# A change to a kernel

A Trainium2 kernel in Tile. Each change is traced through the code before it is run; then its result is given, and at the end why.

## The inputs

From the reference program:

~~~python
D_MODEL = 1024
BATCH = 1
SEQ = 2048
DEPTH = 1
D_PLE = 256
GRID_W = 64
D_NA = D_MODEL // 2
NA_HEADS = 8
NA_HEAD_DIM = D_NA // NA_HEADS
NA_WIN_H = 8
NA_WIN_W = 16
NA_QBLOCK_W = 16
NA_KBLOCK_W = 32
NA_BIAS_H = 2 * NA_WIN_H - 1
NA_BIAS_W = 2 * NA_WIN_W - 1
D_ML = D_MODEL - D_NA
ML_HEADS = 4
ML_HEAD_DIM = D_ML // ML_HEADS
ML_CONV = 5
ML_CHUNK = 128
N_GATES = 4 * ML_HEADS
D_IN = 3 * D_NA + 4 * D_ML + N_GATES
D_MIX = D_NA + D_ML
N_GROUPS = 4
EXPERTS_PER_GROUP = 8
N_EXPERTS = N_GROUPS * EXPERTS_PER_GROUP
TOP_K = 2
D_EXPERT = 512
MOE_BLOCK = 128
EPS = 1e-6
NEG_INF = -1e30
kernel_name = 'hybrid_na2d_mlstm_hmoe_encoder'
_drawn_inputs = setup_inputs
def setup_inputs(seed: int = 0) -> dict:
    key = jax.random.key(seed)
    ks = jax.random.split(key, 26)
    f32 = jnp.float32
    def nrm(k, shape, scale):
        return jax.random.normal(k, shape, f32) * scale
    def gain(k, shape):
        return 1.0 + nrm(k, shape, 0.02)
    f_bias = jnp.linspace(3.0, 6.0, ML_HEADS, dtype=f32)
    b_gate = jnp.concatenate([
        nrm(ks[2], (DEPTH, ML_HEADS), 0.1),
        f_bias + nrm(ks[3], (DEPTH, ML_HEADS), 0.1),
        nrm(ks[4], (DEPTH, ML_HEADS), 0.1),
        f_bias + nrm(ks[5], (DEPTH, ML_HEADS), 0.1)], axis=-1)
    return {
        'x': nrm(ks[0], (BATCH, SEQ, D_MODEL), 1.0),
        'p': nrm(ks[1], (DEPTH, BATCH, SEQ, D_PLE), 1.0),
        'w_in': nrm(ks[6], (DEPTH, D_MODEL, D_IN), D_MODEL ** -0.5),
        'b_gate': b_gate,
        'conv_w': nrm(ks[7], (DEPTH, ML_CONV, 2 * D_ML), ML_CONV ** -0.5),
        'conv_b': nrm(ks[8], (DEPTH, 2 * D_ML), 0.02),
        'rpb': nrm(ks[9], (DEPTH, NA_HEADS, NA_BIAS_H, NA_BIAS_W), 0.1),
        'g_na': gain(ks[10], (DEPTH, D_NA)),
        'g_ml': gain(ks[11], (DEPTH, D_ML)),
        'w_out': nrm(ks[12], (DEPTH, D_MIX, D_MODEL), D_MIX ** -0.5),
        'g_mix': gain(ks[13], (DEPTH, D_MODEL)),
        'g_moe': gain(ks[14], (DEPTH, D_MODEL)),
        'w_route_group': nrm(ks[15], (DEPTH, D_MODEL, N_GROUPS), D_MODEL ** -0.5),
        'b_route_group': nrm(ks[16], (DEPTH, N_GROUPS), 0.01),
        'w_route_expert': nrm(ks[17], (DEPTH, D_MODEL, N_EXPERTS), D_MODEL ** -0.5),
        'b_route_expert': nrm(ks[18], (DEPTH, N_EXPERTS), 0.01),
        'w_exp_gate': nrm(ks[19], (DEPTH, N_EXPERTS, D_MODEL, D_EXPERT), D_MODEL ** -0.5),
        'w_exp_up': nrm(ks[20], (DEPTH, N_EXPERTS, D_MODEL, D_EXPERT), D_MODEL ** -0.5),
        'w_exp_down': nrm(ks[21], (DEPTH, N_EXPERTS, D_EXPERT, D_MODEL), D_EXPERT ** -0.5),
        'g_ple': gain(ks[22], (DEPTH, D_MODEL)),
        'w_ple': nrm(ks[23], (DEPTH, D_PLE, D_MODEL), D_PLE ** -0.5),
        'w_ple_gate': nrm(ks[24], (DEPTH, D_MODEL, D_MODEL), D_MODEL ** -0.5),
        'g_final': gain(ks[25], (D_MODEL,)),
    }
def setup_inputs(seed=0):
    import zlib
    import numpy as np
    out = dict(_drawn_inputs(seed))
    spreads = {}
    factors = {'conv_b': 5.146,
     'g_na': 8.677,
     'g_ml': 16.028,
     'b_route_group': 29.642,
     'b_route_expert': 15.853,
     'g_ple': 64.0,
     'g_final': 7.855,
     'g_moe': 4.965}
    for name, (base, spread) in spreads.items():
        noise = np.random.default_rng([zlib.crc32(name.encode()), seed]).standard_normal(out[name].shape)
        drawn = base * np.exp(spread * noise) if base else spread * noise
        out[name] = jnp.asarray(drawn.astype(out[name].dtype))
    for name, factor in factors.items():
        out[name] = (out[name] * factor).astype(out[name].dtype)
    return out
~~~

## The kernel

This version passes the check below. Parts that the changes do not touch are left out, as marked.

~~~python
import math
from contextlib import ExitStack
import concourse.bass as bass
import concourse.tile as tile
from concourse import mybir
from concourse._compat import with_exitstack
F32 = mybir.dt.float32
R32 = mybir.dt.float32r
BF16 = mybir.dt.bfloat16
I32 = mybir.dt.int32
AF = mybir.ActivationFunctionType
OP = mybir.AluOpType
AX = mybir.AxisListType
PSUM = bass.MemoryType.PSUM
DRAM = bass.MemoryType.DRAM
S = 2048
D = 1024
EPS = 1e-6
NEG = -1e30
CONV = 5
def bcast_rows(ap, n, parts=128, off=0):
    return bass.AP(tensor=ap.tensor, offset=ap.offset + off, ap=[[0, parts], [1, n]])
# ... lines 23 to 29 left out
):
# ... lines 31 to 34 left out
    dpool = ctx.enter_context(tc.tile_pool(name="scratch", bufs=1, space=DRAM))
    cpool = ctx.enter_context(tc.tile_pool(name="consts", bufs=1))
    q_s = dpool.tile([8, 128, S], F32, name="q_s")
    kh_s = dpool.tile([8, 64, S], F32, name="kh_s")
    kl_s = dpool.tile([8, 64, S], F32, name="kl_s")
    v_s = dpool.tile([S, 512], F32, name="v_s")
    qk_s = dpool.tile([1024, S], F32, name="qk_s")
    vm_s = dpool.tile([S, 512], F32, name="vm_s")
    so_s = dpool.tile([S, 512], F32, name="so_s")
    N2, N3 = 10, 3
    T1, T2 = 2.5, 3.0
    NPL = 10
    NB = 32 + N2 + N3
    NOV = 27
    CAPS = (1, N3, 6, N2, 26)
    NT = NB + NOV
    y_s = dpool.tile([2 * S + NT * 128, D], F32, name="y_s")
    ji = cpool.tile([128, 128], I32, name="ji")
    nc.gpsimd.iota(ji, pattern=[[1, 128]], base=0, channel_multiplier=-1)
    ident = cpool.tile([128, 128], F32, name="ident")
    nc.vector.tensor_scalar(ident, ji, 0.0, None, op0=OP.is_equal)
    pair = cpool.tile([128, 64], F32, name="pair")
    for i in (0, 64):
        nc.vector.tensor_copy(pair[i:i + 64], ident[i:i + 64, i:i + 64])
    bg = cpool.tile([128, 16], F32, name="bg")
    nc.sync.dma_start(bg, bcast_rows(b_gate, 16))
    g_i = cpool.tile([128, 2, 4, 16], F32, name="g_i")
    g_f = cpool.tile([128, 2, 4, 16], F32, name="g_f")
    def tok(c):
        return slice(c * 128, c * 128 + 128)
    def rsqrt(pool, ss, n, w):
        v = pool.tile([128, w], F32, name="rs_v")
        nc.vector.tensor_scalar(v, ss, -0.5 / n, -0.5 * EPS, op0=OP.mult, op1=OP.add)
        ri = pool.tile([128, w], I32, name="rs_i")
        nc.vector.tensor_scalar(ri, v.bitcast(I32), 0x7fffffff, 1, op0=OP.bitwise_and, op1=OP.logical_shift_right)
        nc.vector.tensor_scalar(ri, ri, -1, 0x5f3759df - (1 << 22), op0=OP.mult, op1=OP.add)
        r = pool.tile([128, w], F32, name="rs_r")
        t = pool.tile([128, w], F32, name="rs_t")
        y = ri.bitcast(F32)
        for _ in range(3):
            if w == 1:
                nc.vector.scalar_tensor_tensor(t, y, v, y, op0=OP.mult, op1=OP.mult)
            else:
                nc.vector.tensor_tensor(t, y, y, op=OP.mult)
                nc.vector.tensor_tensor(t, t, v, op=OP.mult)
            nc.vector.scalar_tensor_tensor(r, t, 1.5, y, op0=OP.add, op1=OP.mult)
            y = r
        return r
    def rms_scale(pool, src, n, sq):
        ss = pool.tile([128, 1], F32, name="ss")
        nc.scalar.activation(sq, src, AF.Square, accum_out=ss)
        return rsqrt(pool, ss, n, 1)
    def split(hi, lo, src, sc=1.0):
        nc.scalar.activation(hi, src, AF.Copy, scale=sc)
        if isinstance(sc, float) and sc == 1.0:
            return nc.vector.tensor_tensor(lo, src, hi.bitcast(F32), op=OP.subtract)
        else:
            return nc.vector.scalar_tensor_tensor(lo, src, sc, hi.bitcast(F32), op0=OP.mult, op1=OP.subtract)
    def sb(stack, name, bufs, side=None):
        return stack.enter_context(tc.tile_pool(name=name, bufs=bufs, side=side, reuse_waits="tile"))
    def psb(stack, name, bufs, side=None):
        return stack.enter_context(tc.tile_pool(name=name, bufs=bufs, space=PSUM, side=side, reuse_waits="tile"))
    RW = 1088
    rp_s = dpool.tile([8, 128, RW], F32, name="rp_s")
    yn_s = dpool.tile([S, 512], F32, name="yn_s")
    nm_s = dpool.tile([128, 128], F32, name="nm_s")
    wi_s = dpool.tile([128, 128], F32, name="wi_s")
    kn_s = dpool.tile([S, 512], F32, name="kn_s")
    cb_s = dpool.tile([16, 128, 516], F32, name="cb_s")
    h_s = dpool.tile([S, D], F32, name="h_s")
    t_s = dpool.tile([S, D], F32, name="t_s")
    ple_s = dpool.tile([S, D], F32, name="ple_s")
    KC0 = (0, 8, 24, 32)
    CT = (0, 1, 1, 2)
    RB = ((0, 0, 12, 0), (8, 4, 16, -4), (16, 12, 16, -4), (24, 20, 12, -4))
    u_c = cpool.tile([128, 8, 16], F32, name="u_c")
    ws_c = cpool.tile([128, 8, 16], F32, name="ws_c")
    gd_c = cpool.tile([128, 8, 16], F32, name="gd_c")
    dcb = cpool.tile([128, 8, 16], F32, name="dcb")
    rev = cpool.tile([128, 128], F32, name="rev")
    ones = cpool.tile([128, 128], F32, name="ones")
    def gate_prep(gp, gps):
        j2 = gp.tile([128, 128], I32, name="j2", tag="g_b")
        nc.gpsimd.iota(j2, pattern=[[1, 128]], base=-127, channel_multiplier=1)
        nc.vector.tensor_scalar(rev, j2, 0.0, None, op0=OP.is_equal)
        nc.vector.memset(ones, 1.0)
        def T(nm, tag=None):
            return gp.tile([128, 128], F32, name=nm, tag=tag or nm)
        def P(shape):
            return gps.tile(shape, F32, name="gps", tag="mm")
        def local(src, nm):
            ps = P([128, 128])
            v = src.rearrange("p d h c -> p (d h c)")
            nc.tensor.matmul(ps[0:64], v[:, 0:64], ident, start=True, stop=True)
            nc.tensor.matmul(ps[64:128], v[:, 64:128], rev, start=True, stop=True)
            t = T(nm)
            nc.vector.tensor_copy(t, ps)
            return t
# ... lines 133 to 144 left out
        pl = T("g_p")
# ... lines 146 to 148 left out
        nc.vector.scalar_tensor_tensor(pl, pl, 1.0, z, op0=OP.add, op1=OP.mult)
# ... lines 150 to 155 left out
        cm = gp.tile([128, 1], F32, name="g_cm")
# ... lines 157 to 163 left out
        row = gp.tile([1, 2, 8, 16], F32, name="g_row")
        nc.vector.tensor_copy(row.rearrange("p a b c -> p a (b c)"), pr)
        mrow = gp.tile([1, 8, 17], F32, name="g_mr")
# ... lines 167 to 169 left out
        mp_ = gp.tile([1, 8, 16], F32, name="g_mp")
# ... lines 171 to 175 left out
        mc = gp.tile([128, 1], F32, name="g_mc")
        nc.vector.tensor_copy(mc, pc)
        M = T("g_M", "g_e")
        nc.vector.tensor_tensor_scan(M, u, u, mc, OP.max, OP.max)
        nm = T("g_nm", "g_z")
        nc.vector.tensor_scalar(nm, M, -1.0, None, op0=OP.mult)
        wi = T("g_wi", "g_w2")
        nc.scalar.activation(wi, nm, AF.Exp, bias=mc)
# ... lines 184 to 195 left out
        def turned(src):
            ps = P([128, 128])
            nc.tensor.transpose(ps, src, ident)
            t = gp.tile([128, 128], F32, name="g_t", bufs=2)
            nc.vector.tensor_copy(t, ps)
            return t
        for src, dst in ((u, u_c), (ws, ws_c), (gd, gd_c)):
# ... lines 203 to 209 left out
        for src, dst in ((nm, nm_s), (wi, wi_s)):
# ... lines 211 to 216 left out
    def na_phase(wk, psc):
        v_r = v_s.rearrange("(r c) d -> r c d", c=64)
        qhs, kls = [], []
        for i in range(2):
            qhs.append(wk.tile([128, 512], R32, name=f"qh{i}", bufs=1))
            kls.append(wk.tile([128, 1280], R32, name=f"kl{i}", bufs=1))
# ... lines 223 to 226 left out
        def prep(u):
# ... lines 228 to 232 left out
            if h % 4 == 0 and j == 0:
                vL = []
                for rg in range(5):
                    r_ = K0 + 4 * rg
                    vL.append([])
                    for cb in range(4):
                        t = wk.tile([128, 256], F32, name="vL", tag="vL", bufs=20)
# ... lines 240 to 243 left out
            if h % 4 == 0:
                cur["o"] = dict(cur["o"])
                cur["o"][j] = wk.tile([128, 4, 256], F32, name="o_all", bufs=2)
            if j == 0:
                kd = wk.tile([128, 1280], R32, name="kd")
# ... lines 249 to 254 left out
                bt = wk.tile([128, 528], F32, name="bt")
# ... lines 256 to 259 left out
            qt = wk.tile([128, 512], R32, name="qt")
# ... lines 261 to 263 left out
            mn = wk.tile([128, 4], F32, name="mn", bufs=3)
            sm = wk.tile([128, 4], F32, name="sm", bufs=3)
            return cur["k"] + (cur["v"], cur["o"][j], qt, qh, mn, sm)
        def score(u, cb, t):
# ... lines 268 to 274 left out
            sc = psc.tile([128, 512], F32, name="sc")
# ... lines 276 to 279 left out
            pt = wk.tile([128, 512], F32, name="pt", tag="pt", bufs=3)
# ... lines 281 to 286 left out
        def turn_p(u, cb, pt):
            pr, hg, h, j = units[u]
            nch = RB[pr * 2 + j][2] // 4
            tp = psc.tile([128, 4, 128], F32, name="tp")
            for c in range(nch):
                nc.tensor.transpose(tp[:, c, :], pt[:, c * 128:(c + 1) * 128], ident)
            pT = wk.tile([128, 4, 128], F32, name="pT")
            if cb % 2:
                nc.vector.tensor_copy(pT[:, :nch, :], tp[:, :nch, :])
            else:
                nc.scalar.activation(pT[:, :nch, :], tp[:, :nch, :], AF.Copy)
            return pT
        def weigh_v(u, cb, pT, t, po):
# ... lines 300 to 308 left out
            if cb == 3:
                rs = wk.tile([128, 4, 1], F32, name="rs")
# ... lines 311 to 314 left out
        def steps():
            T = {0: prep(0)}
            P, Q, O = {}, {}, {}
            n = len(units) * 4
            for i in range(n + 2):
# ... lines 320 to 328 left out
                if 2 <= i:
                    u, cb = divmod(i - 2, 4)
                    if cb == 0:
                        O[u] = psc.tile([128, 4, 64], F32, name="po", bufs=1)
# ... lines 333 to 335 left out
        def finish(o_all, r0, hg):
            ss = wk.tile([128, 4, 4], F32, name="ss_o")
            for cp in range(2):
                sq = wk.tile([128, 8, 64], F32, name="sq_o", tag="pt", bufs=3)
# ... lines 340 to 351 left out
    def load_vm(pool, c, n):
        v1 = pool.tile([128, 4, 129], F32, name="v1", bufs=n)
        nc.sync.dma_start(v1[:, :, 0:128], vm_s[tok(c), :].rearrange("p (h e) -> p h e", h=4))
        nc.vector.memset(v1[:, :, 128:129], 1.0)
        return v1
    def load_kn(pool, c, n):
        kn = pool.tile([128, 4, 128], F32, name="kn", bufs=n)
        nc.sync.dma_start(kn, kn_s[tok(c), :].rearrange("p (h e) -> p h e", h=4))
        return kn
    def new_state(psp, tag, d, cc, C, Cn, kn, vw, hps=(0, 1)):
        for hp in hps:
            st = psp.tile([128, 2, 129], F32, name="st", tag=tag)
            for j in range(2):
                h = hp * 2 + j
                nc.tensor.matmul(st[:, j, :], kn[:, h, :], vw[:, h, :], start=True, stop=True)
            for j in range(2):
                h = hp * 2 + j
                nc.vector.scalar_tensor_tensor(Cn[:, h, :], C[:, h, :], dcb[:, d * 4 + h, cc:cc + 1], st[:, j, :],
                                               op0=OP.mult, op1=OP.add)
    def state(pool, n):
        return pool.tile([128, 4, 129], F32, name="Cn", tag="C", bufs=n)
    def zero_state(pool, n):
        C = state(pool, n)
        nc.vector.memset(C, 0.0)
        return C
    def backward(pool, psp, tag):
        C = zero_state(pool, 2)
        kn = load_kn(pool, 15, 2)
        for c in range(15, -1, -1):
            nc.gpsimd.dma_start(cb_s[c], C.rearrange("p h e -> p (h e)"))
            if c:
# ... lines 383 to 385 left out
                vw = pool.tile([128, 4, 129], F32, name="vw", bufs=1)
# ... lines 387 to 393 left out
    FILL = 8 * 512
    def drain(g):
        for _ in g:
            pass
    def pull(g, n=1):
        for _ in range(n):
            if next(g, self_) is self_:
                return False
        return True
# ... lines 403 to 405 left out
    with ExitStack() as ph:
# ... lines 407 to 409 left out
        gml = epool.tile([128, 512], F32, name="gml", bufs=1)
        cw = epool.tile([128, CONV, 8], F32, name="cw", bufs=1)
        cb_ = epool.tile([128, 8], F32, name="cb_", bufs=1)
        tail = epool.tile([128, 8, 4], F32, name="tail", bufs=1)
        wpools = []
        def load_w(c0, w, sc=1.0):
            wpool = wpools[-1]
            pieces = []
            for k0 in range(0, 8, 2):
                raw = wpool.tile([128, 2, w], F32, name="w_raw", tag="w_raw", bufs=3)
                nc.sync.dma_start(raw, w_in[k0 * 128:(k0 + 2) * 128, c0:c0 + w].rearrange("(k p) c -> p k c", p=128))
                hi = wpool.tile([128, 2, w], R32, name="w_hi", tag="w_hi")
                lo = wpool.tile([128, 2, w], R32, name="w_lo", tag="w_lo")
                split(hi, lo, raw, sc)
                pieces.append((hi, lo))
            return pieces
        aT = {}
        def norm_tile(xpool, ptp, b, t):
            if t == 0:
                aT[b] = tuple(apool.tile([128, 8, 512], R32, name=n_, tag=n_) for n_ in ("a_hi", "a_lo"))
            hi, lo = aT[b]
            r0 = b * 512 + t * 128
            xt = xpool.tile([128, D], F32, name="xt", bufs=3)
            nc.sync.dma_start(xt, x[r0:r0 + 128, :])
            xn = xpool.tile([128, D], F32, name="xn")
# ... lines 435 to 438 left out
            for k0 in (0, 4):
                tp = ptp.tile([128, 4, 128], F32, name="tp")
# ... lines 441 to 443 left out
        def norm_block(xpool, ptp, b):
            for t in range(4):
                norm_tile(xpool, ptp, b, t)
        def group(ps, pairs):
            n = len(pairs)
            cols, c = 0, ps.shape[1]
            for i, (l_, r_) in enumerate(pairs):
                nc.tensor.matmul(ps, l_, r_, start=(i == 0), stop=(i == n - 1))
                cols += c
                if cols >= FILL and i < n - 1:
                    cols = 0
                    yield
        def col_group(W, ct, b):
            hi, lo = aT[b]
            ps = pmm.tile([128, 512], F32, name="mm")
            sl = slice(ct * 128, ct * 128 + 128)
            pairs = []
            for k in range(8):
                wh, wl = (w_[:, k % 2, sl] for w_ in W[k // 2])
                pairs += [(wh, hi[:, k, :]), (wh, lo[:, k, :]), (wl, hi[:, k, :])]
            yield from group(ps, pairs)
            return ps
        def row_group(W, w, b, t):
            hi, lo = aT[b]
            ps = pmm.tile([128, 512], F32, name="mm")
            sl = slice(t * 128, t * 128 + 128)
            pairs = []
            for k in range(8):
                wh, wl = (w_[:, k % 2, :w] for w_ in W[k // 2])
                pairs += [(hi[:, k, sl], wh), (hi[:, k, sl], wl), (lo[:, k, sl], wh)]
            yield from group(ps[:, :w], pairs)
            return ps
        def do_qk(W, u, b, pool, is_k):
            for ct in range(2):
                h0 = u * 4 + ct * 2
                ps = yield from col_group(W, ct, b)
                eh = pool.tile([128, 512], R32, name="eh")
                el = pool.tile([128, 512], R32, name="el")
# ... lines 482 to 494 left out
        def do_v(W, u, b, ts=range(4)):
            for t in ts:
                ps = yield from row_group(W, 256, b, t)
                ev = epool.tile([128, 512], F32, name="ev")
                nc.scalar.activation(ev[:, :256], ps[:, :256], AF.Copy)
                r0 = b * 512 + t * 128
                nc.scalar.dma_start(v_s[r0:r0 + 128, u * 256:u * 256 + 256], ev[:, :256])
                yield
        def do_vog(W, u, b, ts=range(4)):
            c0 = u * 260
            for t in ts:
                ps = yield from row_group(W, 260, b, t)
                ev = epool.tile([128, 512], F32, name="ev")
# ... lines 508 to 527 left out
        def natural_k(left=0):
            while len(held) > left:
                h, t0, n, acc = held.pop(0)
                for j0 in (0, 512):
# ... lines 532 to 535 left out
                    tp = pmm.tile([128, 4, 128], F32, name="mm")
                    kt = epool.tile([128, 4, 128], F32, name="ev")
# ... lines 538 to 549 left out
        def do_mqk(W, u, b):
            for ct in range(2):
                c = u * 2 + ct
                z = epool.tile([128, 520], F32, name="z")
# ... lines 554 to 567 left out
                acc = epool.tile([128, 520], F32, name="acc", bufs=3)
# ... lines 569 to 582 left out
        with ExitStack() as p0:
# ... lines 584 to 586 left out
            gm = xpool.tile([128, D], F32, name="gm", bufs=1)
            def unit(kind, u):
                if kind == "q":
                    return load_w(u * 256, 256, 0.125), lambda W, b: do_qk(W, u, b, xpool, False)
                if kind == "k":
                    return load_w(512 + u * 256, 256), lambda W, b: do_qk(W, u, b, xpool, True)
                if kind == "v":
                    return load_w(1024 + u * 256, 256), lambda W, b: do_v(W, u, b)
                if kind == "g":
                    return load_w(2560 + u * 260, 260), lambda W, b: do_vog(W, u, b)
                return load_w(1536 + u * 256, 256), lambda W, b: do_mqk(W, u, b)
            def run(units, blocks):
                us = [unit(*u) for u in units]
                for b in blocks:
                    for W, f in us:
                        drain(f(W, b))
            def late(units, blocks):
                us = [unit(*units[0])]
                for i in range(len(units)):
                    if i + 1 < len(units):
                        us.append(unit(*units[i + 1]))
                    W, f = us[i]
                    for b in blocks:
                        yield from f(W, b)
# ... lines 611 to 634 left out
            rt = xpool.tile([8, 26, 32], F32, name="xt", bufs=3)
# ... lines 636 to 682 left out
    w1 = cpool.tile([128, 16], F32, name="w1")
    w2 = cpool.tile([128, 16], F32, name="w2")
    lcs = ExitStack()
    lc = sb(lcs, "l_c", 1)
    with ExitStack() as ph:
# ... lines 688 to 690 left out
        io = lc.tile([128, 128], F32, name="io")
        nc.gpsimd.iota(io, pattern=[[1, 128]], base=0, channel_multiplier=0, allow_small_or_imprecise_dtypes=True)
        oh1 = lc.tile([128, 16, 32], F32, name="oh1")
        oh2 = lc.tile([128, 16, 32], F32, name="oh2")
        logit = lc.tile([128, 16, 36], F32, name="logit")
        mk = []
        for d, op in ((0, OP.is_lt), (1, OP.is_gt)):
            m = lc.tile([128, 1, 128], F32, name=f"mk{d}")
            nc.vector.tensor_scalar(m[:, 0, :], ji, 0.0, NEG, op0=op, op1=OP.mult)
            mk.append(m.to_broadcast([128, 4, 128]))
        gmo = lc.tile([128, D], F32, name="gmo")
        nc.sync.dma_start(gmo, bcast_rows(g_moe, D))
        wr = lc.tile([128, 8, 36], F32, name="wr")
        nc.sync.dma_start(wr[:, :, 0:4], w_route_group[0].rearrange("(k p) g -> p k g", p=128))
        nc.sync.dma_start(wr[:, :, 4:36], w_route_expert[0].rearrange("(k p) g -> p k g", p=128))
        gnc = lc.tile([128, 4], F32, name="gnc")
        nc.sync.dma_start(gnc, g_na.rearrange("o (k p) -> p (o k)", p=128))
        gmc = lc.tile([128, 8], F32, name="gmc")
# ... lines 709 to 711 left out
        def weigh(d, cc, v1):
            vw = lw.tile([128, 4, 129], F32, name="vw")
            wv = ws_c[:, d * 4:d * 4 + 4, cc:cc + 1]
            nc.gpsimd.tensor_tensor(vw, v1, wv.to_broadcast([128, 4, 129]), op=OP.mult)
            return vw
        def scores(c):
            qT = lw.tile([128, 4, 128], F32, name="qT")
            nc.sync.dma_start(qT, qv[:, 0:4, tok(c)])
            kT = lw.tile([128, 4, 128], F32, name="kT")
            nc.sync.dma_start(kT, qv[:, 4:8, tok(c)])
            qk = pqk.tile([128, 4, 128], F32, name="qk")
# ... lines 723 to 725 left out
            for d in range(2):
                cc = c if d == 0 else 15 - c
                bc = lw.tile([128, 4, 128], F32, name="bc")
                nc.sync.dma_start(bc, bass.AP(tensor=nm_s.tensor, offset=nm_s.offset + (d * 64 + cc) * 128,
                                              ap=[[0, 128], [2048, 4], [1, 128]]))
                qw = lw.tile([128, 4, 128], F32, name="qw", bufs=4)
                nc.sync.dma_start(qw, bass.AP(tensor=wi_s.tensor, offset=wi_s.offset + (d * 64 + cc) * 128,
                                              ap=[[0, 128], [2048, 4], [1, 128]]))
                nc.gpsimd.tensor_tensor(bc, bc, mk[d], op=OP.add)
                nc.gpsimd.tensor_tensor(qw, qw, qT, op=OP.mult)
                E = lw.tile([128, 4, 128], F32, name="E", bufs=4)
                for h in range(4):
# ... lines 738 to 741 left out
        def sides(c):
            v1 = load_vm(lw, c, 3)
            Cb = lw.tile([128, 4, 129], F32, name="Cb")
            nc.sync.dma_start(Cb, cb_s[c].rearrange("p (h e) -> p h e", h=4))
            kn = load_kn(lw, c, 3)
            so = lw.tile([128, 4, 128], F32, name="so")
            nc.sync.dma_start(so, so_s[tok(c), :].rearrange("p (h e) -> p h e", h=4))
            return v1, Cb, kn, so
# ... lines 750 to 760 left out
        def load_wo(k0, k1):
            for k in range(k0, k1):
                raw = lw.tile([128, D], F32, name="wo_raw", tag=("tn", "hx")[k % 2], bufs=2)
                nc.sync.dma_start(raw, w_out[0, k * 128:(k + 1) * 128, :])
                hi = wopool.tile([128, D], R32, name="wo_hi", bufs=8)
                lo = wopool.tile([128, D], R32, name="wo_lo", bufs=8)
                split(hi, lo, raw, gnc[:, k:k + 1] if k < 4 else 1.0)
                his.append(hi)
                los.append(lo)
        pnd = psb(ph, "l_nd", 2)
        pmm = psb(ph, "l_mm", 3)
        def mix(c, d, hf, Eq, v1, Cd):
            cc = c if d == 0 else 15 - c
            E, qw = Eq
            dn = lw.tile([128, 4], F32, name="dn")
            for hp_ in range(2):
                nd = pnd.tile([128, 2, 129], F32, name="nd", tag="nd")
# ... lines 778 to 794 left out
        def head_norm(hf, so):
            ss = lw.tile([128, 4], F32, name="ss_m")
            sq = lw.tile([128, 128], F32, name="sq_m", bufs=1)
            for h in range(4):
                nc.scalar.activation(sq, hf[:, h, :], AF.Square, accum_out=ss[:, h:h + 1])
            r = rsqrt(lw, ss, 128, 4)
            for h in range(4):
                nc.vector.scalar_tensor_tensor(hf[:, h, :], hf[:, h, :], r[:, h:h + 1], so[:, h, :],
                                               op0=OP.mult, op1=OP.mult)
        def turn(c, hf):
            yn = lw.tile([128, 512], F32, name="yn")
            nc.sync.dma_start(yn, yn_s[tok(c), :])
            yh = lw.tile([128, 8, 128], R32, name="yh")
            yl = lw.tile([128, 8, 128], R32, name="yl")
            for k0 in (0, 4):
                ty = pmm.tile([128, 4, 128], F32, name="mm")
                for j in range(4):
                    src = yn[:, j * 128:j * 128 + 128] if k0 == 0 else hf[:, j, :]
                    nc.tensor.transpose(ty[:, j, :], src, ident)
                split(yh[:, k0:k0 + 4, :], yl[:, k0:k0 + 4, :], ty)
            return yh, yl
        def project(c2, yh, yl, hx):
            ps = pmm.tile([128, 512], F32, name="mm")
            cs = slice(c2 * 512, c2 * 512 + 512)
            m = 0
            for k in range(8):
                for a_, w_ in ((yh, his[k]), (yh, los[k]), (yl, his[k])):
                    nc.tensor.matmul(ps, a_[:, k, :], w_[:, cs], start=(m == 0), stop=(m == 23))
                    m += 1
            nc.vector.tensor_tensor(hx[:, cs], ps, hx[:, cs], op=OP.add)
        def norm_t(c, hx):
            nc.gpsimd.dma_start(h_s[tok(c), :], hx)
            tn = lw.tile([128, D], F32, name="tn")
            r = rms_scale(lw, hx, D, tn)
            nc.vector.scalar_tensor_tensor(tn, hx, r, gmo, op0=OP.mult, op1=OP.mult)
            nc.gpsimd.dma_start(t_s[tok(c), :], tn)
            return hx, r
        def turn_t(hx):
            tT = lw.tile([128, 8, 128], F32, name="tT", bufs=1)
            for k0 in (0, 4):
                tp = pmm.tile([128, 4, 128], F32, name="mm")
                for k in range(4):
                    nc.tensor.transpose(tp[:, k, :], hx[:, (k0 + k) * 128:(k0 + k + 1) * 128], ident)
                nc.scalar.activation(tT[:, k0:k0 + 4, :], tp, AF.Copy)
            return tT
        def route(c, tT, r):
            lg = pmm.tile([128, 36], F32, name="mm")
            for k in range(8):
                nc.tensor.matmul(lg, tT[:, k, :], wr[:, k, :], start=(k == 0), stop=(k == 7))
            nc.vector.tensor_scalar(logit[:, c, :], lg, r, None, op0=OP.mult)
        br = lc.tile([128, 36], F32, name="br")
        nc.sync.dma_start(br[:, 0:4], bcast_rows(b_route_group, 4))
        nc.sync.dma_start(br[:, 4:36], bcast_rows(b_route_expert, 32))
        el = lc.tile([128, 16, 32], F32, name="el")
        el2 = lc.tile([128, 16, 32], F32, name="el2")
        oh = lc.tile([128, 16, 32], BF16, name="oh")
        gl = lc.tile([128, 16, 4], F32, name="gl")
        og = lc.tile([128, 16, 4], F32, name="og")
        sm = [lc.tile([128, 16], F32, name=f"sm{j}") for j in range(6)]
        def tt(o, a, b_, op):
            nc.vector.tensor_tensor(o, a, b_, op=op)
        def be(ap, n=32, c=16):
            return ap.rearrange("p (o e) -> p o e", o=1).to_broadcast([128, c, n])
# ... lines 858 to 860 left out
            def b3(ap, n):
                return ap[:, cc].rearrange("p (c o) -> p c o", o=1).to_broadcast([128, nb, n])
            def red(o, src, op):
                nc.vector.tensor_reduce(o[:, cc], src[:, cc], axis=AX.X, op=op)
            def first_max(m, ix, eq, src, n):
                e_ = eq[:, cc]
                red(m, src, OP.max)
                tt(e_, src[:, cc], b3(m, n), OP.is_lt)
                nc.vector.scalar_tensor_tensor(e_, e_, 1000.0, be(io[:, 0:n], n, nb), op0=OP.mult, op1=OP.add)
                red(ix, eq, OP.min)
                tt(e_, be(io[:, 0:n], n, nb), b3(ix, n), OP.is_equal)
# ... lines 872 to 900 left out
        C = zero_state(lw, 3)
        with tc.manual_schedule(engines={mybir.EngineType.PE}):
            for i in range(1, 21):
# ... lines 904 to 906 left out
                if 0 <= c1 < 16:
                    Eqs, (v1, Cb, kn, so) = s0.pop(c1)
                    hf = lw.tile([128, 4, 128], F32, name="hf", bufs=3)
# ... lines 910 to 914 left out
                    if c1 < 15:
                        new_state(pst, "st", 0, c1, C, Cn, kn, vw, (1,))
                        C = Cn
# ... lines 918 to 923 left out
                if 0 <= c3 < 16:
                    yh, yl = s2.pop(c3)
                    hx = lw.tile([128, D], F32, name="hx")
# ... lines 927 to 943 left out
    idx = cpool.tile([128, NT], I32, name="idx")
    dst = cpool.tile([128, NT], I32, name="dst")
    eid = cpool.tile([1, 32], I32, name="eid")
    oid = cpool.tile([1, NOV], I32, name="oid")
    novr = cpool.tile([1, 1], I32, name="novr")
    with ExitStack() as ph:
# ... lines 950 to 953 left out
        def rt3(nm, n=32):
            return rp.tile([128, 16, n], F32, name=nm)
        vcol = rp.tile([128, 32], F32, name="vcol")
        nc.gpsimd.iota(vcol, pattern=[[128, 32]], base=1, channel_multiplier=1, allow_small_or_imprecise_dtypes=True)
        dump = rp.tile([128, NT], F32, name="dump")
        nc.gpsimd.iota(dump, pattern=[[128, NT]], base=2 * S + 1, channel_multiplier=1,
                       allow_small_or_imprecise_dtypes=True)
        tri = rp.tile([128, 128], BF16, name="tri")
        nc.vector.tensor_scalar(tri, ji, 0.0, -1.0, op0=OP.is_le, op1=OP.mult)
        fresh = rp.tile([128, 32, 16], F32, name="fresh")
        nc.vector.memset(fresh, 1.0)
        nc.vector.memset(fresh[:, :, 0:1], 0.0)
        caps = rp.tile([128, len(CAPS)], F32, name="caps")
        for j, v_ in enumerate(CAPS):
            nc.gpsimd.memset(caps[:, j:j + 1], float(v_))
        oneb = rp.tile([128, 128], BF16, name="oneb")
# ... lines 970 to 972 left out
        tb = rps.tile([128, 16, 32], F32, name="tb")
        nc.tensor.matmul(tb.rearrange("p c e -> p (c e)"), oneb, ohv, start=True, stop=True)
        px = rps.tile([128, 16, 32], F32, name="px")
        nc.tensor.matmul(px.rearrange("p c e -> p (c e)"), tri, ohv, start=True, stop=True)
        pre = rp.tile([128, 32, 16], F32, name="pre")
        tbe = rp.tile([128, 32, 16], F32, name="tbe")
# ... lines 979 to 984 left out
        def r1(nm):
            return rp.tile([128, 32], F32, name=nm)
        key = r1("key")
        nc.vector.scalar_tensor_tensor(key, cnt, 32.0, io[:, 0:32], op0=OP.mult, op1=OP.subtract)
        cmpm = rp.tile([128, 32, 32], F32, name="cmpm")
# ... lines 990 to 996 left out
        under = rp.tile([128, 32, len(CAPS)], F32, name="under")
# ... lines 998 to 1008 left out
        ovi = rp.tile([128, 32], I32, name="ovi")
# ... lines 1010 to 1025 left out
        ecol = rp.tile([32, 2], F32, name="ecol")
# ... lines 1027 to 1029 left out
        def by_rank(col, row, op, hi_, o_):
            pc = rps.tile([32, 32], F32, name="pc")
            nc.tensor.matmul(pc[:, 0:1], row[0:1, :], ones[0:1, 0:1], start=True, stop=True)
            rc = rp.tile([32, 1], F32, name="rc", bufs=2)
            nc.vector.tensor_copy(rc, pc[:, 0:1])
            em = rp.tile([32, 32], F32, name="em", bufs=2)
            nc.vector.tensor_scalar(em, io[0:32, 0:32], rc, None, op0=op)
            pe_ = rps.tile([32, 32], F32, name="pc")
            nc.tensor.matmul(pe_[0:1, :], ecol[:, col:col + 1], em, start=True, stop=True)
            nc.vector.tensor_scalar(o_, pe_[0:1, 0:hi_], 31.0, None, op0=OP.min)
# ... lines 1040 to 1042 left out
        pix = rps.tile([128, NT], F32, name="pix")
        n = 0
        iom = io[:, 0:NT]
        for kk, o_ in enumerate((oh1, oh2)):
            tt(o_, o_, sl, OP.mult)
            sf = rp.tile([128, 16], F32, name=f"sf{kk}")
            nc.vector.tensor_reduce(sf, o_, axis=AX.X, op=OP.add)
            bi = rp.tile([128, 16], I32, name=f"bi{kk}")
            nc.vector.tensor_copy(bi, sf)
            nc.vector.tensor_scalar(bi, bi, 7, None, op0=OP.arith_shift_right)
            bf = rp.tile([128, 16], F32, name=f"bf{kk}")
            nc.vector.tensor_copy(bf, bi)
            of = rp.tile([128, 16], F32, name=f"of{kk}")
            nc.vector.scalar_tensor_tensor(of, bf, -128.0, sf, op0=OP.mult, op1=OP.add)
            for c in range(16):
                oo = rp.tile([128, 128], F32, name="oo", bufs=16)
                (nc.gpsimd if c % 3 == 2 else nc.vector).tensor_scalar(oo, io, of[:, c:c + 1], None, op0=OP.is_equal)
                ob = rp.tile([128, NT], F32, name="ob", bufs=16)
# ... lines 1061 to 1064 left out
        ixs = rp.tile([128, NT], F32, name="ixs")
# ... lines 1066 to 1071 left out
        wpr = pp.tile([128, 2, D], F32, name="wpr", bufs=1)
        nc.sync.dma_start(wpr, w_ple[0].rearrange("(k p) c -> p k c", p=128))
        wph = pp.tile([128, 2, D], R32, name="wph", bufs=1)
        wpl = pp.tile([128, 2, D], R32, name="wpl", bufs=1)
        split(wph, wpl, wpr)
        pt_ = pp.tile([128, NPL, 256], F32, name="pt_p", bufs=1)
        nc.sync.dma_start(pt_, p[0, 0, 0:NPL * 128, :].rearrange("(t p) f -> p t f", p=128))
        for c in range(NPL):
            pt = pt_[:, c, :]
            tp = pps.tile([128, 2, 128], F32, name="ptp")
            for k in range(2):
                nc.tensor.transpose(tp[:, k, :], pt[:, k * 128:k * 128 + 128], ident)
            th = pp.tile([128, 2, 128], R32, name="pth")
            tl = pp.tile([128, 2, 128], R32, name="ptl")
            split(th, tl, tp)
            po = pp.tile([128, D], F32, name="po_p")
            for c2 in range(2):
                ps = pps.tile([128, 512], F32, name="pmm")
# ... lines 1090 to 1100 left out
    with ExitStack() as ph:
        NPC = 14
        wp = ph.enter_context(tc.tile_pool(name="m_w", reuse_waits="tile", bufs=NPC))
        pgu = ph.enter_context(tc.tile_pool(name="m_gu", reuse_waits="tile", bufs=5, space=PSUM))
        ptr = ph.enter_context(tc.tile_pool(name="m_tr", reuse_waits="tile", bufs=3, space=PSUM))
        def wide():
            return wp.tile([128, D], F32, name="yo", tag="yo", bufs=3)
        wide()
        gpl = wp.tile([128, 8], F32, name="gpl", bufs=1)
        nc.sync.dma_start(gpl, g_ple.rearrange("o (k p) -> p (o k)", p=128))
        def piece(src, sc=1.0):
            raw = wp.tile([128, D], F32, name="m_raw", tag="m_raw", bufs=4)
            nc.sync.dma_start(raw.rearrange("p (k c) -> p k c", k=src.shape[1]), src)
            hi = wp.tile([128, D], R32, name="m_hi", tag="m_hi")
            lo = wp.tile([128, D], R32, name="m_lo", tag="m_lo")
            split(hi, lo, raw, sc)
            return hi, lo
        def pieces(w_, ev, k0=0, k1=4):
            rows = w_.shape[2] // 4
            return [piece(w_[0, bass.ds(ev, 1), k * rows:(k + 1) * rows, :]
                          .rearrange("o (k p) f -> p (o k) f", p=128)) for k in range(k0, k1)]
        def half_in(pool, src, n, nm, bufs, out_):
            hl = pool.tile([128, n, 128], R32, name=nm + "h", bufs=bufs)
            out_.append((hl, None))
            tp = ptr.tile([128, n, 64], F32, name="tr")
            for k in range(n):
                sk = src[:, k * 128:(k + 1) * 128]
                if nm == "h":
                    nc.tensor.matmul(tp[:, k, :], sk, pair, start=True, stop=True)
                else:
                    nc.tensor.transpose(tp[:, k, :], sk, ident[0:64, 0:64])
            split(hl[:, :, 0:64], hl[:, :, 64:128], tp)
            yield
        def turn_in(pool, src, n, nm, bufs, out_, half=False):
            if half:
                yield from half_in(pool, src, n, nm, bufs, out_)
                return
            hi, lo = (pool.tile([128, 8 if nm == "x" else n, 128], R32, name=nm + q, bufs=bufs) for q in "hl")
            out_.append((hi, lo))
            for k0 in range(0, n, 4):
                tp = ptr.tile([128, 4, 128], F32, name="tr")
                for k in range(4):
                    nc.tensor.transpose(tp[:, k, :], src[:, (k0 + k) * 128:(k0 + k + 1) * 128], ident)
                low = split(hi[:, k0:k0 + 4, :], lo[:, k0:k0 + 4, :], tp)
                yield low
        def transposed(pool, src, n, nm, bufs, half=False):
            out_ = []
            for low in turn_in(pool, src, n, nm, bufs, out_, half):
                pass
            return out_[0] + (low,)
        def prod(pairs, wts, w, c0, q0=0, q1=8, nq=None):
            per = D // w
            n = per * (nq or len(wts))
            for q, (wh, wl) in list(enumerate(wts))[q0:q1]:
                for ps, hi, lo in pairs:
                    for kk in range(per):
                        k = q * per + kk
                        o = kk * w + c0
                        ops = ((hi, wh), (hi, wl), (lo, wh))[:2 if lo is None else 3]
                        for i, (a_, w_) in enumerate(ops):
                            nc.tensor.matmul(ps, a_[:, k, :], w_[:, o:o + 512], start=(k == 0 and i == 0),
                                             stop=(k == n - 1 and i == len(ops) - 1))
        def fold(o_, ps):
            nc.scalar.activation(o_, ps[0:64], AF.Copy)
            nc.vector.tensor_tensor(o_, ps[64:128], o_, op=OP.add)
        with tc.tile_pool(name="m_x", reuse_waits="tile", bufs=2) as mp:
            scat = []
            def gather(ixs_):
                xgs = []
                for ix in ixs_:
                    xg = mp.tile([128, D], F32, name="xg", bufs=3)[0:ix.shape[0]]
                    nc.gpsimd.indirect_dma_start(out=xg, out_offset=None, in_=t_s,
                                                 in_offset=bass.IndirectOffsetOnAxis(ap=ix, axis=0))
                    xgs.append(xg)
                return xgs
            def turn_x(xgs, out_):
                for xg in xgs:
                    yield from turn_in(mp, xg, xg.shape[1] // 128, "x", 4, out_, xg.shape[0] == 64)
            def banks(xs):
                return [(pgu.tile([128, 512], F32, name="gu"), xh, xl) for xh, xl in xs]
            def silu(gs_):
                hss = []
                for ps, _, xl in gs_:
                    hs = mp.tile([128, 512], F32, name="hs", bufs=3)
                    if xl is None:
                        gf = mp.tile([64, 512], F32, name="gf", bufs=1)
# ... lines 1187 to 1193 left out
            def gated(hss, us):
                for hs, (ps, _, _) in zip(hss, us):
                    nc.vector.tensor_tensor(hs, ps, hs, op=OP.mult)
            def turn_h(hs, ds_):
                return transposed(mp, hs, 4, "h", 2, ds_.shape[0] == 64)
            def down(h_, weights, ds_, side=None, again=False):
                hh, hl, _ = h_
                yo = wide()
                for c2 in range(2):
                    if side:
                        pull(side)
                    ps_y = pgu.tile([128, 512], F32, name="gu")
# ... lines 1206 to 1217 left out
            def cap_of(r):
                return 64 + 64 * sum(r < v_ for v_ in CAPS)
# ... lines 1220 to 1226 left out
            def slots(tab, r):
                b0 = r + min(r, N2) + min(r, N3)
                return [tab[0:min(128, cap_of(r) - j * 128), b0 + j:b0 + j + 1]
                        for j in range(1 + (r < N2) + (r < N3))]
            def fetch(r):
                return gather(slots(idx, r))
# ... lines 1233 to 1236 left out
            with tc.For_i(0, nov) as j:
                oe = mp.tile([1, 1], I32, name="oe")
                nc.vector.tensor_copy(oe, oid[0:1, bass.ds(j, 1)])
                ov_ = nc.sync.value_load(oe[0:1, 0:1], min_val=0, max_val=31)
                ox = mp.tile([128, 1], I32, name="ox")
                nc.vector.tensor_copy(ox, idx[:, bass.ds(j + NB, 1)])
                od = mp.tile([128, 1], I32, name="od")
# ... lines 1244 to 1253 left out
            def ple_tile(t):
                yo = wide()
                xh, xl = xs[t // 4]
                k = t % 4 * 2
                for c2 in range(2):
                    ps = pgu.tile([128, 512], F32, name="gu")
                    prod([(ps, xh[:, k:k + 2, :], xl[:, k:k + 2, :])], wpe, 1024, c2 * 512)
                    nc.scalar.activation(yo[:, c2 * 512:c2 * 512 + 512], ps, AF.Copy)
                nc.scalar.dma_start(ple_s[tok(NPL + t), :], yo)
            with tc.manual_schedule(engines={mybir.EngineType.PE}):
# ... lines 1264 to 1266 left out
                for n, r in enumerate(order + [None]):
                    if r is not None:
# ... lines 1269 to 1275 left out
                        else:
                            nxt = []
                            for t in range(NPL, 16, 4):
                                m = min(4, 16 - t)
                                pg = mp.tile([128, D], F32, name="xg", bufs=3)
# ... lines 1281 to 1299 left out
                    if r is not None:
                        prod(gs_, wgt, 512, 0, cut, 4)
                        hss = silu(gs_)
                        if last is None or ups == 0:
                            ups = 0
                        else:
# ... lines 1306 to 1330 left out
        ep = ph.enter_context(tc.tile_pool(name="e_x", reuse_waits="tile", bufs=2))
        es = sb(ph, "e_s", 4)
        wg = [piece(w_ple_gate[0, k * 128:k * 128 + 128, :].rearrange("(k p) f -> p k f", p=128), gpl[:, k:k + 1])
              for k in range(8)]
        late = {}
        def ple_in(c):
            ys = [ep.tile([128, D], F32, name="yg", bufs=3) for _ in range(2)]
            h = ep.tile([128, D], F32, name="h2", bufs=4)
            nc.sync.dma_start(h, h_s[tok(c), :])
            if c == 0:
                late["g"] = ep.tile([128, D], F32, name="gfi", bufs=1)
                late["p"] = ep.tile([128, D], F32, name="pl")
            for yg, r0, w_ in zip(ys, (0, S), (w1, w2)):
                nc.sync.dma_start(yg, y_s[r0 + c * 128:r0 + c * 128 + 128, :])
                nc.vector.scalar_tensor_tensor(h, yg, w_[:, c:c + 1], h, op0=OP.mult, op1=OP.add)
            return h, rms_scale(es, h, D, yg)
        def ple_half(nn, r, n_, c2):
            ps = pgu.tile([128, 512], F32, name="gu")
            prod([(ps, *nn)], wg, 1024, c2 * 512)
            nc.scalar.activation(n_[:, c2 * 512:c2 * 512 + 512], ps, AF.Sigmoid, scale=r)
        def ple_out(c, h, n_):
            if c == 0:
                nc.sync.dma_start(late["g"], bcast_rows(g_final, D))
            gfi = late["g"]
            pl = late["p"] if c == 0 else ep.tile([128, D], F32, name="pl")
            nc.sync.dma_start(pl, ple_s[tok(c), :])
            nc.vector.tensor_tensor(n_, n_, pl, op=OP.mult)
            nc.gpsimd.tensor_tensor(h, h, n_, op=OP.add)
            r = rms_scale(es, h, D, n_)
            if c < 14:
                nc.scalar.activation(n_, h, AF.Copy, scale=r)
                nc.gpsimd.tensor_tensor(n_, n_, gfi, op=OP.mult)
            else:
                nc.vector.scalar_tensor_tensor(n_, h, r, gfi, op0=OP.mult, op1=OP.mult)
            nc.gpsimd.dma_start(out[tok(c), :], n_)
        with tc.manual_schedule(engines={mybir.EngineType.PE}):
            hn = {0: ple_in(0)}
            *nn, low = transposed(ep, hn[0][0], 8, "n", 2)
            with tc.issue_after(low.ins):
                hn[1] = ple_in(1)
            for c in range(16):
                if c + 2 < 16:
                    hn[c + 2] = ple_in(c + 2)
                h, r = hn.pop(c)
                n3 = wide()
                ple_half(nn, r, n3, 0)
                if c < 15:
                    *nx, _ = transposed(ep, hn[c + 1][0], 8, "n", 2)
                ple_half(nn, r, n3, 1)
                ple_out(c, h, n3)
                if c < 15:
                    nn = nx
_INS = ['x', 'p', 'w_in', 'b_gate', 'conv_w', 'conv_b', 'rpb', 'g_na', 'g_ml', 'w_out', 'g_mix', 'g_moe',
        'w_route_group', 'b_route_group', 'w_route_expert', 'b_route_expert',
# ... lines 1385 to 1404 left out
def host_arrays(inputs):
    import numpy as np
    arrays = {n: np.ascontiguousarray(inputs[n]) for n in _INS}
    arrays['na_hot'], arrays['na_bad'] = _na_consts()
    return arrays
def kernel(**inputs):
# ... lines 1411 to 1414 left out
    for name, a in host_arrays(inputs).items():
        arrays[f"in_{name}_dram"] = a
        args.append(nc.dram_tensor(f"in_{name}_dram", a.shape, mybir.dt.from_np(a.dtype), kind="ExternalInput").ap())
    args.append(nc.dram_tensor("out_0_dram", (1, S, D), F32, kind="ExternalOutput").ap())
# ... lines 1419 to 1423 left out
~~~

## The check

Each version is built for the chip and then run in the instruction-level simulator with its race detector on. The run must end, and the outputs must be finite and agree with the reference within bounds. A version can fail by a data race, a semaphore race, a deadlock, NaN or inf, wrong values, a read of memory that it has not written, or a refusal by the build. The simulator fills memory that was never written with NaN and refuses most reads of bytes that still belong to an earlier tile. Tile gives a tile its slot at its first write; tiles of one tag take their slots in the order in which the code first writes them, while other ready work may be reordered; a deadlock over slots is found when the kernel is built. The race detector takes semaphore waits and drains, with what follows from them, as order. Queue order serves between TensorE's matmuls and transposes, except in the row-tile case below; on another engine it does not order a compute instruction's write after an earlier compute instruction's read, whatever the distance. It also counts as data races, when nothing orders them, two engines on one PSUM bank and 32-partition quadrant, reads included; two matmuls from different row tiles of one tiling mode into one bank and quadrant; and two Pool instructions in which different Q7 cores both read or both write the same 16 partitions, the cores being counted from each operand's start partition. A wait on an engine's compute instruction covers its earlier compute instructions. Most reads of SBUF or PSUM bytes last written under another tensor's name are refused, padding included.

## Change 1, to the kernel above

~~~diff
--- before.py
+++ after.py
@@ -42,6 +42,7 @@
     vm_s = dpool.tile([S, 512], F32, name="vm_s")
     so_s = dpool.tile([S, 512], F32, name="so_s")
     N2, N3 = 10, 3
+    WOP = range(8)
     T1, T2 = 2.5, 3.0
     NPL = 10
     NB = 32 + N2 + N3
@@ -84,12 +85,13 @@
         ss = pool.tile([128, 1], F32, name="ss")
         nc.scalar.activation(sq, src, AF.Square, accum_out=ss)
         return rsqrt(pool, ss, n, 1)
-    def split(hi, lo, src, sc=1.0):
+    def split(hi, lo, src, sc=1.0, eng=None):
         nc.scalar.activation(hi, src, AF.Copy, scale=sc)
+        eng = eng or nc.vector
         if isinstance(sc, float) and sc == 1.0:
-            return nc.vector.tensor_tensor(lo, src, hi.bitcast(F32), op=OP.subtract)
+            return eng.tensor_tensor(lo, src, hi.bitcast(F32), op=OP.subtract)
         else:
-            return nc.vector.scalar_tensor_tensor(lo, src, sc, hi.bitcast(F32), op0=OP.mult, op1=OP.subtract)
+            return eng.scalar_tensor_tensor(lo, src, sc, hi.bitcast(F32), op0=OP.mult, op1=OP.subtract)
     def sb(stack, name, bufs, side=None):
         return stack.enter_context(tc.tile_pool(name=name, bufs=bufs, side=side, reuse_waits="tile"))
     def psb(stack, name, bufs, side=None):
@@ -764,7 +766,7 @@
                 nc.sync.dma_start(raw, w_out[0, k * 128:(k + 1) * 128, :])
                 hi = wopool.tile([128, D], R32, name="wo_hi", bufs=8)
                 lo = wopool.tile([128, D], R32, name="wo_lo", bufs=8)
-                split(hi, lo, raw, gnc[:, k:k + 1] if k < 4 else 1.0)
+                split(hi, lo, raw, gnc[:, k:k + 1] if k < 4 else 1.0, nc.gpsimd if k in WOP else None)
                 his.append(hi)
                 los.append(lo)
         pnd = psb(ph, "l_nd", 2)
@@ -1135,7 +1137,10 @@
             if half:
                 yield from half_in(pool, src, n, nm, bufs, out_)
                 return
-            hi, lo = (pool.tile([128, 8 if nm == "x" else n, 128], R32, name=nm + q, bufs=bufs) for q in "hl")
+            if isinstance(bufs, int):
+                hi, lo = (pool.tile([128, 8 if nm == "x" else n, 128], R32, name=nm + q, bufs=bufs) for q in "hl")
+            else:
+                hi, lo = bufs
             out_.append((hi, lo))
             for k0 in range(0, n, 4):
                 tp = ptr.tile([128, 4, 128], F32, name="tr")
@@ -1333,17 +1338,28 @@
         wg = [piece(w_ple_gate[0, k * 128:k * 128 + 128, :].rearrange("(k p) f -> p k f", p=128), gpl[:, k:k + 1])
               for k in range(8)]
         late = {}
+        def slot(nm, j, dt=F32):
+            return ep.tile([128, D], dt, name=nm, tag=f"{nm}{j}", bufs=1)
         def ple_in(c):
-            ys = [ep.tile([128, D], F32, name="yg", bufs=3) for _ in range(2)]
-            h = ep.tile([128, D], F32, name="h2", bufs=4)
+            ys = [slot("yg", c * 2 % 4 + j) for j in range(2)]
+            if c == 0:
+                for nm, j in (("yg", 2), ("h2", 0), ("h2", 1)):
+                    slot(nm, j)
+                late["g"] = ep.tile([128, D], F32, name="gfi", bufs=1)
+                slot("h2", 2)
+                slot("yg", 3)
+                slot("nh", 0, R32)
+                late["p"] = ep.tile([128, D], F32, name="pl")
+                slot("nl", 0, R32)
+                slot("h2", 3)
+            h = slot("h2", c % 4)
             nc.sync.dma_start(h, h_s[tok(c), :])
-            if c == 0:
-                late["g"] = ep.tile([128, D], F32, name="gfi", bufs=1)
-                late["p"] = ep.tile([128, D], F32, name="pl")
             for yg, r0, w_ in zip(ys, (0, S), (w1, w2)):
                 nc.sync.dma_start(yg, y_s[r0 + c * 128:r0 + c * 128 + 128, :])
                 nc.vector.scalar_tensor_tensor(h, yg, w_[:, c:c + 1], h, op0=OP.mult, op1=OP.add)
             return h, rms_scale(es, h, D, yg)
+        def turned(c):
+            return [slot("n" + q, c % 2, R32).rearrange("p (k t) -> p k t", k=8) for q in "hl"]
         def ple_half(nn, r, n_, c2):
             ps = pgu.tile([128, 512], F32, name="gu")
             prod([(ps, *nn)], wg, 1024, c2 * 512)
@@ -1365,7 +1381,7 @@
             nc.gpsimd.dma_start(out[tok(c), :], n_)
         with tc.manual_schedule(engines={mybir.EngineType.PE}):
             hn = {0: ple_in(0)}
-            *nn, low = transposed(ep, hn[0][0], 8, "n", 2)
+            *nn, low = transposed(ep, hn[0][0], 8, "n", turned(0))
             with tc.issue_after(low.ins):
                 hn[1] = ple_in(1)
             for c in range(16):
@@ -1375,7 +1391,7 @@
                 n3 = wide()
                 ple_half(nn, r, n3, 0)
                 if c < 15:
-                    *nx, _ = transposed(ep, hn[c + 1][0], 8, "n", 2)
+                    *nx, _ = transposed(ep, hn[c + 1][0], 8, "n", turned(c + 1))
                 ple_half(nn, r, n3, 1)
                 ple_out(c, h, n3)
                 if c < 15:
~~~

### Trace

1. The diff, hunk by hunk.
 - `WOP = range(8)`: a new constant, read in `load_wo`.
 - `split(..., eng=None)`: the low-half subtraction can go to another engine, with VectorE as the default.
 - `load_wo`: passes `nc.gpsimd` for `k in WOP`. It touches `raw` (tags `tn`/`hx`), `wo_hi`, `wo_lo` and `gnc`.
 - `turn_in`: `bufs` may be a pair of ready tiles instead of a count.
 - `ple_in`: `yg`, `h2`, `nh` and `nl` become tags of one slot each through `slot`. At c = 0 several tiles are named only to fix the layout.
 - `turned(c)`: supplies `nh{c%2}`/`nl{c%2}` as `[128, 8, 128]` views. Two calls of `transposed` pass it.

2. `WOP` and `split`. `range(8)` holds every k that `load_wo(k0, k1)` can use, since `his` and `los` are indexed 0..7. So all eight low halves go to Pool. Other printed callers pass no `eng`, and `eng = eng or nc.vector` returns them to VectorE. Those include the callers whose `src` is in PSUM (`tp`, `ty`), which Pool could not read. Does any PSUM source reach Pool? In `load_wo`, `raw = lw.tile(...)` is SBUF, as are `hi` and `lo` in `wopool` (its opening is left out, but R32 weights that feed `matmul` as `rhs` must be SBUF). The Trainium skill's PSUM page bars GpSimd from PSUM; no operand here is there.

3. Operands by k. At k = 0, `sc` is `gnc[:, 0:1]`, not a float, so Pool gets `scalar_tensor_tensor(lo, raw, gnc[:,0:1], hi.bitcast(F32), mult, subtract)`, with shapes [128,1024], [128,1] and [128,1024]. At k = 3 it is the same. At k = 4 and 7, `sc` is 1.0 and Pool gets `tensor_tensor` subtract, a form already issued there (`nc.gpsimd.tensor_tensor(bc, bc, mk[d], op=OP.add)`).
 Is the first form legal on Pool? Pool already takes a per-partition pointer scalar: `(nc.gpsimd if c % 3 == 2 else nc.vector).tensor_scalar(oo, io, of[:, c:c + 1], ...)`. It also takes two tensor inputs. The combined instruction on Pool appears nowhere in the printed code, and in `ple_out` the Pool path splits into an ACT copy with scale plus a Pool multiply. That may be load balance or a limit. The Trainium skill does not say whether `scalar_tensor_tensor` is allowed there. This remains a residual risk, not a finding.

4. Ordering of the Pool subtraction. ACT writes `hi`; Pool reads `hi` and `raw` and writes `lo`; PE reads `hi` and `lo` in `project`. Each crosses engines through tiles, so Tile emits the waits. `raw` has tag `tn` for even k and `hx` for odd k, two slots each. At k = 4 the new `raw` reuses the slot of k = 0, and its DMA must now wait for Pool's read instead of VectorE's; release depends on all accessors.
 Is there trouble between Q7 cores? Every operand starts at partition 0 and covers 128, so core k stays on its own 16 partitions for each read and write. `gnc` also starts at 0. That clears the Pool-to-Pool case with the neighbours (`bc`, `qw`, `vw`), which start at 0 too.
 The calls of `load_wo` are in left-out lines, so its exact place in the queue is unknown. Its inputs are only DMAs and an ACT copy, and nothing in it waits on PE results except a possible slot release.

5. Values. `lo = raw*sc - hi` with the same operand order and the same operators, so the result is the same fp32 expression. Pool's ordinary elementwise path computes in fp32. No value shift of consequence.

6. `turn_in`. `turned(0)` returns a list, so `isinstance(bufs, int)` is false and `hi, lo = bufs`. All earlier callers pass integers: "x" with 4, "h" with 2. Half calls return before the test. `slot(...)` is [128,1024] R32; `"p (k t) -> p k t"` with k = 8 gives [128,8,128], the former shape. The writes `hi[:, k0:k0+4, :]` at k0 = 0 and 4 cover all 1024 columns before `prod` reads `a_[:, k, :]` for k = 0..7. Nothing is left unwritten.

7. The named-only tiles. At c = 0: `yg0`, `yg1` are real; `yg2`, `h20`, `h21`, `h22`, `yg3`, `nh0`, `nl0`, `h23` are never accessed. Then `h = slot("h2", 0)` asks again for tag `h20`, whose single slot might be held by the dummy. Does that deadlock? A tile gets its slot at its first write, and the dummy has none, so the real `h20` tile takes the slot. The bare `wide()` before `gpl` relies on that same rule. `late["g"]` and `late["p"]` are written later, in `ple_out(0)`.

8. Rotation of `h2`. h(c) sits in slot c%4. At loop c = 0, `ple_in(2)` takes slot 2 while 0 and 1 live. At c = 2, `ple_in(4)` takes slot 0 and needs h(0) free; its last accessors are in `ple_out(0)`, emitted two trips earlier. At c = 13, `ple_in(15)` takes slot 3, last held by h(11), finished at c = 11. No cycle.

9. Rotation of `yg`. `c*2 % 4 + j` gives 0,1 for even c and 2,3 for odd c. `ple_in(2)` reuses 0 and 1 after the `ple_in(0)` reads and its Square, which writes `yg` j = 1 through `sq`. Those need only DMA, VectorE and ACT. `ple_in(1)` under `issue_after(low.ins)` uses slots 2 and 3, and `low` is still the last VectorE split.

10. Rotation of `nh`/`nl`. At c = 0, `turned(1)` takes slot 1 while `nn` in slot 0 is still read by `ple_half(.., 1)`. At c = 1, `turned(2)` takes slot 0; its readers are the c = 0 matmuls, ahead of the new transposes in PE's manual order. At c = 14, `turned(15)` takes slot 1, last read at c = 13. The new `split` waits on completed PE reads, and PE waits on nothing behind it. The order holds.

11. Space: `yg` grows from 3 to 4 slots, +4096 bytes. `h2`, `nh`, `nl` keep 4, 2 and 2.
 - `m_w`: `yo` 12288, `m_raw` 16384, `m_hi` and `m_lo` 14×4096 each = 114688, `gpl` 32; 143392.
 - `e_x`: 16384 + 16384 + 4096 + 8192 + 8192 + 8192 = 61440.
 - `e_s`: five small tags × 4 × 32 = 640.
 - `consts` as printed: 512+512+256+64+1024+2048+1024+128+576+288 = 6432.
 - Sum 211904, against about 212,800. It fits with about 900 bytes to spare. Unseen tiles in `cpool` or `m_w` could eat into that, and the printed lines show none.

12. Weighing. Slots, order, shapes and values close on printed lines. The riskiest new access is Pool's `scalar_tensor_tensor` for k = 0..3: its waits are closed by dependency tracking on `hi`, `raw` and `lo`, and its memory by `raw = lw.tile(...)`. Its legality on Pool is supported only by kin forms. A refusal for that, or for the thin space margin, would come first if anything fails. The expected result is that the version passes.

Verdict before the run: it passes the check (chance of passing: 66 in 100).

### Result

The version was refused by the build.

~~~text
ValueError: I-10077: Engine Pool is invalid for TensorScalarPtr instruction. Must be DVE. A scalar_tensor_tensor runs only on the Vector engine (DVE), and the compiler refuses the program. Use nc.vector.scalar_tensor_tensor
  line 1436, in kernel: kernel_body(tc, *args)
  line 908, in kernel_body: load_wo(3 * i - 3, min(3 * i, 8))
  line 769, in load_wo: split(hi, lo, raw, gnc[:, k:k + 1] if k < 4 else 1.0, nc.gpsimd if k in WOP else None)
  line 94, in split: return eng.scalar_tensor_tensor(lo, src, sc, hi.bitcast(F32), op0=OP.mult, op1=OP.subtract)
~~~

## Trying a fix

The build refuses an instruction on Pool: `scalar_tensor_tensor` runs only on the Vector engine. Step 3 left this legality open as a residual risk. `load_wo` passes `gnc[:, k:k + 1]` as `sc` for k below 4, so `split` takes its else branch, and `WOP = range(8)` sends that branch to `nc.gpsimd`. The call shown, `load_wo(3 * i - 3, min(3 * i, 8))`, meets such a k at once for i = 1, with k = 0. For k = 4 to 7, `sc` is 1.0 and the branch is a plain `tensor_tensor`, a form that Pool already runs. The repair must keep the scaled subtractions on VectorE. Narrowing `WOP` does so and keeps the moved work that Pool can take. No other printed call of `split` passes `eng`.

~~~diff
--- before.py
+++ after.py
@@ -43,5 +43,5 @@
     so_s = dpool.tile([S, 512], F32, name="so_s")
     N2, N3 = 10, 3
-    WOP = range(8)
+    WOP = range(4, 8)
     T1, T2 = 2.5, 3.0
     NPL = 10
~~~

Pool now gets only the four `tensor_tensor` subtractions of k = 4 to 7, while k = 0 to 3 return to VectorE as before the change. The patch adds no tile. What remains is whatever the first refusal hid: the R32 output written by Pool, the tiles in `ple_in` that are named but never written, and the about 900 bytes to spare by step 11. The bare `wide()` supports the second, so a pass is likely. Chance of passing: 80 in 100.

The patched version passed the check.

The run confirms that the build takes `tensor_tensor` on Pool for k = 4 to 7, and the check finds no fault in the rest of the change that the refusal had hidden; the patched version was not run on a chip. The patch cures the fault and gives up the move of four of the eight subtractions. "Must keep the scaled subtractions on VectorE" is too strong: `split` could split that branch into a Pool `tensor_scalar` multiply and a `tensor_tensor` subtract, untried.

## Why change 1 failed

The rule comes from the message: the build accepts a `scalar_tensor_tensor` on the Vector engine alone. Before the change `split` named `nc.vector` in both branches, so no caller could send the scaled form elsewhere, whatever its `sc`. The new `eng` argument removed that protection.

On a chip. The build refuses this version, so no program exists and nothing reaches a chip.

The trace in hindsight. Step 3 reached the exact instruction, `scalar_tensor_tensor(lo, raw, gnc[:,0:1], ...)` on Pool. It then left the engine's legality open as "a residual risk, not a finding", and step 12 leaned on "kin forms". Pool's `tensor_scalar` with a pointer scalar and its `tensor_tensor` were allowed to stand for the combined instruction.

The printed code pointed the other way. Every other `scalar_tensor_tensor` in it is on `nc.vector`. In `ple_out` the path for `c < 14` takes an ACT copy with `scale=r` plus `nc.gpsimd.tensor_tensor`, where the VectorE path does the same in one `scalar_tensor_tensor`. Step 3 saw this, wrote that it "may be load balance or a limit", and did not follow up the second reading. The code gives strong evidence here and the message gives the proof.

The patched version keeps the `ep` tags of one slot each, so its run bears out the conclusion of steps 6 to 10 about them. Step 12's other worry, the thin space margin, is not a fault: the patched version has the same tiles and builds.

To carry over. When a helper gains an engine argument, check each branch's instruction on the new engine by its own name: Pool takes `tensor_tensor` and `tensor_scalar` in this kernel, but the build refuses `scalar_tensor_tensor` there.
